# A change to a kernel

A Trainium2 kernel in Tile. Each change is traced through the code before it is run; then its result is given, and at the end why.

## The inputs

From the reference program:

~~~python
D_MODEL = 1024
BATCH = 1
SEQ = 1024
DEPTH = 1
CHUNK = 64
PLE_DIM = 256
D_FF = 2816
NORM_EPS = 1e-6
S5_WIDTH = 512
S5_GROUP = 16
S5_GROUPS = S5_WIDTH // S5_GROUP
S5_STATE = 64
S5_DT_MIN = 1e-3
S5_DT_MAX = 1e-1
HG_HEADS = 8
HG_EXPAND = 128
HG_WIDTH = HG_HEADS * HG_EXPAND
N_BRANCHES = 2
IN_SPLITS = (S5_WIDTH, HG_WIDTH, HG_WIDTH, HG_WIDTH, HG_WIDTH, D_MODEL, D_MODEL)
IN_COLS = S5_WIDTH + 4 * HG_WIDTH + N_BRANCHES * D_MODEL
kernel_name = 'hybrid_s5_hgrn2_macaron_block'
_first_inputs = setup_inputs
_narrow_inputs = setup_inputs
~~~

## The kernel

This version passes the check below. Parts that the changes do not touch are left out, as marked.

~~~python
import concourse.bass as bass
import concourse.tile as tile
from concourse import mybir
from concourse._compat import with_exitstack
F32 = mybir.dt.float32
F32R = mybir.dt.float32r
I32 = mybir.dt.int32
AF = mybir.ActivationFunctionType
ALU = mybir.AluOpType
P = 128
D = 1024
L = 1024
HALF = 512
KB = D // P
# ... lines 15 to 25 left out
SC = 16
HEADS = 8
HC = 128
NHC = L // HC
# ... lines 30 to 38 left out
class Weights:
    def __init__(self, tc, ctx, raw_bufs, hl_bufs):
        self.nc = tc.nc
        self.raw = ctx.enter_context(tc.tile_pool(name="wraw", bufs=raw_bufs))
        self.hl = ctx.enter_context(tc.tile_pool(name="whl", bufs=hl_bufs))
# ... lines 44 to 49 left out
    def _make(self, key, src):
        nc = self.nc
        raw = self.raw.tile([P, 1024], F32, tag="raw", name="wraw")
        nc.sync.dma_start(out=raw, in_=src)
        hi = self.hl.tile([P, 1024], F32R, tag="hi", name="whi")
        lo = self.hl.tile([P, 1024], F32R, tag="lo", name="wlo")
# ... lines 56 to 62 left out
    def get(self, key):
        while key not in self.made:
            assert len(self.made) < self.depth, key
            self._make(*self.order[self.pos])
            self.pos += 1
        return self.made[key]
    def done(self, *keys):
        for k in keys:
            del self.made[k]
        self.ahead()
class Block:
    def __init__(self, ctx, tc, io):
        self.tc = tc
        self.nc = nc = tc.nc
        self.io = io
        E = ctx.enter_context
        self.const = E(tc.tile_pool(name="const", bufs=1))
        self.ps = E(tc.tile_pool(name="ps", bufs=1, space=bass.MemoryType.PSUM))
        self.main = E(tc.tile_pool(name="main", bufs=1))
        self.dram = E(tc.tile_pool(name="dram", bufs=1, space=bass.MemoryType.DRAM))
        self.r1 = self.main.tile([P, 16, HALF], F32, name="r1")
        self.xh = self.main.tile([P, 16, HALF], F32R, name="xh")
        self.xl = self.main.tile([P, 16, HALF], F32R, name="xl")
        self.tmp = E(tc.tile_pool(name="tmp", bufs=8))
        self.w = Weights(tc, ctx, 3, 4)
        self.queue = []
        self.waiting = []
        c = self.const
        self.ones = c.tile([P, P], F32, name="ones")
        nc.vector.memset(self.ones, 1.0)
        self.rs = c.tile([P, 2, HALF], F32, name="rs")
        self.rst = c.tile([P, KB], F32, name="rst")
        self.gain = {}
    def load_consts(self):
        nc, c, io = self.nc, self.const, self.io
        for n in ["ffn1_norm", "mix_norm", "ffn2_norm", "ple_norm", "final_norm", "hg_out_norm"]:
            t = c.tile([P, KB], F32, name="g_" + n)
            nc.scalar.dma_start(out=t, in_=io[n])
            self.gain[n] = t
        self.ident = c.tile([P, P], F32, name="ident")
        nc.scalar.dma_start(out=self.ident, in_=io["c_ident"])
        self.masks = c.tile([P, 7, 64], F32, name="masks")
        nc.scalar.dma_start(out=self.masks, in_=io["c_mask"])
    def psum(self):
        return self.ps.tile([P, HALF], F32, tag="mm", name="mm", bufs=4)
    def aux(self):
        return self.ps.tile([P, HALF], F32, tag="aux", name="aux", bufs=4)
    def t(self):
        return self.tmp.tile([P, HALF], F32, tag="t", name="t")
    def tick(self):
        q = self.queue
        if q and isinstance(q[0], int):
            q[0] -= 1
# ... lines 116 to 122 stand in the diff
        for w in self.waiting:
            w[0] -= 1
        ready = [w for w in self.waiting if w[0] <= 0]
# ... lines 126 to 135 stand in the diff
    def split(self, i, src, lo_engine):
# ... lines 137 to 159 stand in the diff
        for k, x in blocks or [(k, k) for k in range(KB)]:
            c = slice(k * P, (k + 1) * P)
            i = 2 * x + h
            pairs.append((hi[:, c], lo[:, c], self.xh[:, i, :], self.xl[:, i, :]))
        self.mm3(ps, pairs, ticks=ticks)
        return ps
    def rsqrt_mean(self, out, ssum, n, tile=None):
        nc = self.nc
        tile = tile or self.t
        m, q, y = tile(), tile(), out
        nc.vector.tensor_scalar(out=m, in0=ssum, scalar1=1.0 / n, scalar2=EPS, op0=ALU.mult, op1=ALU.add)
        nc.vector.tensor_scalar(out=y.bitcast(I32), in0=m.bitcast(I32), scalar1=-0.5, scalar2=1597463007.0,
                                op0=ALU.mult, op1=ALU.add)
        for _ in range(3):
            nc.vector.tensor_tensor(out=q, in0=y, in1=y, op=ALU.mult)
            nc.vector.scalar_tensor_tensor(out=q, in0=q, scalar=-0.5, in1=m, op0=ALU.mult, op1=ALU.mult)
            nc.vector.scalar_tensor_tensor(out=y, in0=q, scalar=1.5, in1=y, op0=ALU.add, op1=ALU.mult)
    def sumsq_step(self, accs, j, h):
        nc = self.nc
        if j == 0:
            accs[h] = self.t()
            nc.scalar.activation(accs[h], self.hsrc(j, h), AF.Square)
        else:
            sq = self.t()
            nc.scalar.activation(sq, self.hsrc(j, h), AF.Square)
            nc.gpsimd.tensor_tensor(out=accs[h], in0=accs[h], in1=sq, op=ALU.add)
    def norm_rs(self, h, acc, out=None):
        ps = self.aux()
        self.nc.tensor.matmul(ps, self.ones, acc, start=True, stop=True)
        self.rsqrt_mean(self.rs[:, h, :], ps, D)
    def norm_x(self, j, h, gain):
        g = self.gain[gain][:, j:j + 1]
        i = 2 * j + h
        self.nc.scalar.activation(self.xh[:, i, :], self.hsrc(j, h), AF.Copy, scale=g)
        self.nc.vector.scalar_tensor_tensor(out=self.xl[:, i, :], in0=self.hsrc(j, h), scalar=g,
                                            in1=self.xh[:, i, :].bitcast(F32), op0=ALU.mult, op1=ALU.subtract)
    def units(self, unit, name, first=0, last=0, mid=None, end=None):
        def group(js):
            for h in range(2):
                for j in js:
                    unit(j, h)
                    if h:
                        self.w.done((name, j))
# ... lines 203 to 210 left out
    def ffn_plan(self, name):
        groups = [list(range(s, min(NF, s + GROUP))) for s in range(0, NF, GROUP)]
        io = self.io
        order = []
        for gi, g in enumerate(groups):
            for i, f in enumerate(g):
                order += [((name, "g", f), io[name + "_w_gate"][f]), ((name, "u", f), io[name + "_w_up"][f])]
                if gi and i == 0:
                    order += [((name, "d", q), io[name + "_w_down"][q]) for q in groups[gi - 1]]
        order += [((name, "d", f), io[name + "_w_down"][f]) for f in groups[-1]]
        self.w.plan(order)
        return groups
    def ffn(self, name, groups, apool, between=None, finish=None):
        nc, w = self.nc, self.w
        act = {}
        def gate_up(f, h):
            pg = self.proj((name, "g", f), h)
            pu = self.proj((name, "u", f), h)
            rs = self.rs[:, h, :]
            sg = self.t()
            nc.vector.tensor_tensor(out=sg, in0=pg, in1=rs, op=ALU.mult)
            nc.scalar.activation(sg, sg, AF.Silu)
            a = self.t()
            nc.vector.tensor_tensor(out=a, in0=pu, in1=rs, op=ALU.mult)
            nc.vector.tensor_tensor(out=a, in0=a, in1=sg, op=ALU.mult)
            ah, al = act[f]
            nc.scalar.activation(ah[:, h, :], a, AF.Copy)
            nc.vector.tensor_tensor(out=al[:, h, :], in0=a, in1=ah[:, h, :].bitcast(F32), op=ALU.subtract)
        def down(g, h, each=None):
            for j in range(KB):
                ps = self.psum()
                c = slice(j * P, (j + 1) * P)
                pairs = []
                for f in g:
                    hi, lo = w.get((name, "d", f))
                    pairs.append((hi[:, c], lo[:, c], act[f][0][:, h, :], act[f][1][:, h, :]))
                self.mm3(ps, pairs)
                dst = self.hsrc(j, h)
                nc.vector.scalar_tensor_tensor(out=dst, in0=ps, scalar=0.5, in1=dst, op0=ALU.mult, op1=ALU.add)
                if each:
                    each(j, h)
        for gi, g in enumerate(groups):
            for f in g:
                act[f] = (apool.tile([P, 2, HALF], F32R, tag="ah", name="ah"),
                          apool.tile([P, 2, HALF], F32R, tag="al", name="al"))
            for i, f in enumerate(g):
                for h in range(2):
                    gate_up(f, h)
                w.done((name, "g", f), (name, "u", f))
                if gi and i == 0:
# ... lines 261 to 268 stand in the diff
    def exp_small(self, pool, out, x, shape, tag):
        v = self.nc.vector
        n = pool.tile(shape, F32, name=tag + "n")
# ... lines 272 to 274 left out
        v.tensor_scalar(out=n, in0=r, scalar1=LOG2E, scalar2=MAGIC, op0=ALU.mult, op1=ALU.add)
        v.tensor_scalar(out=n, in0=n, scalar1=MAGIC, scalar2=None, op0=ALU.subtract)
        v.scalar_tensor_tensor(out=r, in0=n, scalar=-LN2_HI, in1=r, op0=ALU.mult, op1=ALU.add)
        v.scalar_tensor_tensor(out=r, in0=n, scalar=-LN2_LO, in1=r, op0=ALU.mult, op1=ALU.add)
        v.tensor_scalar(out=out, in0=r, scalar1=EXP_C[0], scalar2=EXP_C[1], op0=ALU.mult, op1=ALU.add)
        for c in EXP_C[2:]:
            v.tensor_tensor(out=out, in0=out, in1=r, op=ALU.mult)
            v.tensor_scalar(out=out, in0=out, scalar1=c, scalar2=None, op0=ALU.add)
        v.tensor_scalar(out=n1, in0=n, scalar1=0.5, scalar2=MAGIC, op0=ALU.mult, op1=ALU.add)
        v.tensor_scalar(out=n1, in0=n1, scalar1=MAGIC, scalar2=None, op0=ALU.subtract)
        v.tensor_tensor(out=n, in0=n, in1=n1, op=ALU.subtract)
        for e in (n1, n):
            v.tensor_scalar(out=e, in0=e, scalar1=127.0, scalar2=8388608.0, op0=ALU.add, op1=ALU.mult)
            v.tensor_copy(out=r.bitcast(I32), in_=e)
            v.tensor_tensor(out=out, in0=out, in1=r, op=ALU.mult)
    def lower_bound(self, p):
# ... lines 291 to 294 left out
        raw = p.tile([P, 2, HEADS], F32, name="lbraw")
        nc.sync.dma_start(out=raw, in_=self.io["hg_lower_bound"])
# ... lines 297 to 302 left out
        v.tensor_tensor(out=m, in0=e[:, 0, :], in1=e[:, 1, :], op=ALU.add)
        v.reciprocal(out=m, in_=m)
        v.tensor_tensor(out=self.lb, in0=e[:, 0, :], in1=m, op=ALU.mult)
        v.tensor_scalar(out=self.lb1, in0=self.lb, scalar1=-1.0, scalar2=1.0, op0=ALU.mult, op1=ALU.add)
    def cmul(self, pool, ore, oim, are, aim, bre, bim, shape):
# ... lines 308 to 315 left out
        v.tensor_tensor(out=oim, in0=oim, in1=t, op=ALU.add)
    def s5_params(self, pool):
        nc, io, c = self.nc, self.io, self.const
# ... lines 319 to 322 left out
        nc.sync.dma_start(out=lre, in_=io["s5_lam_re"])
        nc.sync.dma_start(out=lim, in_=io["s5_lam_im"])
        nc.sync.dma_start(out=a, in_=io["s5_log_dt"])
# ... lines 326 to 333 left out
        for out, shift in ((sn, 0.0), (cs, 0.25)):
            v.tensor_scalar(out=b, in0=a, scalar1=INV_2PI, scalar2=shift, op0=ALU.mult, op1=ALU.add)
            v.tensor_scalar(out=b, in0=b, scalar1=MAGIC, scalar2=MAGIC, op0=ALU.add, op1=ALU.subtract)
            v.tensor_copy(out=d, in_=a)
            for piece in TWO_PI:
                v.scalar_tensor_tensor(out=d, in0=b, scalar=-piece, in1=d, op0=ALU.mult, op1=ALU.add)
            if shift:
# ... lines 341 to 346 stand in the diff
        v.tensor_tensor(out=self.pim[1], in0=er, in1=sn, op=ALU.mult)
# ... lines 348 to 353 stand in the diff
        v.tensor_tensor(out=a, in0=a, in1=lre, op=ALU.max)
        v.tensor_scalar(out=b, in0=lim, scalar1=-1.0, scalar2=None, op0=ALU.mult)
        v.tensor_tensor(out=b, in0=b, in1=lim, op=ALU.max)
# ... lines 357 to 362 left out
        v.tensor_tensor(out=d, in0=d, in1=er, op=ALU.add)
# ... lines 364 to 384 left out
        nc.sync.dma_start(out=self.d5, in_=io["s5_d"])
# ... lines 386 to 388 left out
    def s5_mats(self, pool, b):
        nc, io = self.nc, self.io
# ... lines 391 to 395 left out
        for dst, n in ((c1, "s5_c1"), (c2, "s5_c2"), (b1, "s5_b1"), (b2, "s5_b2")):
            nc.sync.dma_start(out=dst, in_=io[n][:, gs, :])
# ... lines 398 to 428 left out
        ps = self.aux()
        for g in range(4):
            nc.tensor.transpose(ps[:, g * P:(g + 1) * P], pw[:, g, :, :].rearrange("p a b -> p (a b)"), self.ident)
        pt = self.t()
        nc.scalar.activation(pt, ps, AF.Copy)
        nc.sync.dma_start(out=self.pd[b], in_=pt.rearrange("p (g q) -> p g q", g=4))
        ps = self.aux()
# ... lines 436 to 438 left out
        kt = self.t()
        k4 = kt[0:GH, :].rearrange("p (g q) -> p g q", g=4)
        nc.scalar.activation(kt[0:GH, :], ps[0:GH, :], AF.Copy)
        dd = t("s5dd", [GH, 4, GH])
        v.tensor_tensor(out=dd, in0=self.d5[:, gs].unsqueeze(2).broadcast_to([GH, 4, GH]),
                        in1=self.ident[0:GH, 0:GH].unsqueeze(1).broadcast_to([GH, 4, GH]), op=ALU.mult)
        v.tensor_tensor(out=k4[:, :, 0:GH], in0=k4[:, :, 0:GH], in1=dd, op=ALU.add)
        nc.sync.dma_start(out=self.kd[:, gs, :], in_=k4)
    def s5_input(self):
# ... lines 448 to 450 left out
        for j in range(4):
            for h in range(2):
                ps = self.proj(("s5in", j), h)
                u = self.t()
                nc.vector.tensor_tensor(out=u.rearrange("p (s c) -> p c s", s=T5),
                                        in0=ps.rearrange("p (c s) -> p c s", s=T5),
                                        in1=self.rs[:, h, :].rearrange("p (c s) -> p c s", s=T5), op=ALU.mult)
                nc.sync.dma_start(out=self.su[j, :, :, h * HN:(h + 1) * HN],
                                  in_=u.rearrange("p (s c) -> p s c", s=T5))
            self.w.done(("s5in", j))
    def s5_steps(self, pool):
# ... lines 462 to 464 left out
        mm = self.r1[:, 8:16, :].rearrange("p b (g c) -> p (b g) c", g=4)
# ... lines 466 to 468 left out
        NS = NCH // SC
        r4 = xr.rearrange("p g (a i) -> p g a i", i=NS)
        i4 = xi.rearrange("p g (a i) -> p g a i", i=NS)
        steps = []
        def load():
            nc.gpsimd.memset(mm, 0.0)
            nc.vector.memset(xs[:, :, 0:1], 0.0)
            for s in range(T5):
                nc.sync.dma_start(out=u2[16 * s:16 * s + 16, :, :],
# ... lines 478 to 484 stand in the diff
            ps = self.aux()
            for g in range(4):
                nc.tensor.matmul(ps[:, g * P:(g + 1) * P], pt[:, g, :], u2[:, 4 * b + g, :], start=True, stop=True)
            p4 = ps.rearrange("p (a two c) -> p a two c", two=2, c=NCH)
            gp = slice(2 * b, 2 * b + 2)
            for gl in range(2):
                rows = slice(64 * gl, 64 * gl + 64)
                nc.scalar.activation(xr[rows, gp, :], p4[0:64, :, gl, :], AF.Copy)
                nc.scalar.activation(xi[rows, gp, :], p4[64:128, :, gl, :], AF.Copy)
        for b in range(8):
            steps.append(lambda b=b: feed(b))
        def madd(dre, dim, sre, sim, lre, lim, shape):
# ... lines 497 to 509 left out
            v.tensor_tensor(out=dre, in0=dre, in1=p1, op=ALU.add)
            v.tensor_tensor(out=dre, in0=dre, in1=p2, op=ALU.subtract)
            v.tensor_tensor(out=dim, in0=dim, in1=p3, op=ALU.add)
            v.tensor_tensor(out=dim, in0=dim, in1=p4, op=ALU.add)
        GP = G // 2
        def local(i):
            s = [P, GP, SC]
            bc = lambda x: x[:, 1, :].unsqueeze(2).broadcast_to(s)
# ... lines 518 to 530 stand in the diff
            bc = lambda x: x[:, i + 1, gs].unsqueeze(2).broadcast_to(s)
            madd(r4[:, gs, 1:, i], i4[:, gs, 1:, i], r4[:, gs, 0:SC - 1, NS - 1], i4[:, gs, 0:SC - 1, NS - 1],
                 bc(self.chr), bc(self.chi), s)
        def stack(b):
            gp = slice(2 * b, 2 * b + 2)
            x4 = xs.rearrange("p (a two) c -> p a two c", two=2)
            for gl in range(2):
                rows = slice(64 * gl, 64 * gl + 64)
                nc.scalar.activation(x4[0:64, gp, gl, 1:NCH], xr[rows, gp, 0:NCH - 1], AF.Copy)
                nc.scalar.activation(x4[64:128, gp, gl, 1:NCH], xi[rows, gp, 0:NCH - 1], AF.Copy)
        def outp(b):
            qt = pool.tile([P, 4, P], F32, tag="s5mat", name="s5qt", bufs=3)
            nc.sync.dma_start(out=qt, in_=self.qd[b])
            ps = self.aux()
            for g in range(4):
                o = ps[:, g * P:(g + 1) * P]
                nc.tensor.matmul(o, mm[:, 4 * b + g, :], u2[:, 4 * b + g, :], start=True, stop=False)
                nc.tensor.matmul(o, qt[:, g, :], xs[:, 4 * b + g, :], start=False, stop=True)
# ... lines 549 to 560 stand in the diff
                nc.sync.dma_start(out=self.sy.rearrange("j p s c -> (j p) s c")[:, s, :].rearrange(
                    "(g h) c -> h g c", h=GH), in_=u2[16 * s:16 * s + 16, :, :])
        steps.append(store)
        return steps
    def hg_setup(self, pool):
# ... lines 566 to 573 left out
        self.hsmall = pool.tile([P, HALF], F32, name="hsmall")
        self.hss = pool.tile([P, NHC], F32, name="hss")
        self.hrs = pool.tile([P, NHC], F32, name="hrs")
        self.small = pool
# ... lines 578 to 590 stand in the diff
        nc.scalar.activation(s1, z, AF.Sigmoid)
        nc.vector.tensor_scalar(out=self.hf[:, cols], in0=s1, scalar1=self.lb1[:, j:j + 1],
                                scalar2=self.lb[:, j:j + 1], op0=ALU.mult, op1=ALU.add)
        nc.scalar.activation(s2, z, AF.Sigmoid, scale=-1.0)
        nc.vector.tensor_scalar(out=self.hk[j % 2][:, cols], in0=s2, scalar1=self.lb1[:, j:j + 1],
# ... lines 596 to 602 stand in the diff
        nc.vector.tensor_tensor(out=self.hsrc(j, h), in0=s1, in1=z, op=ALU.mult)
    def hg_v(self, pr):
        nc = self.nc
        wa, wb = self.w.get(("va", pr)), self.w.get(("vb", pr))
        for t2 in range(NHC // 2):
            ps = self.psum()
            for q in range(2):
                tb = 2 * t2 + q
                h, o = tb // 4, (tb % 4) * P
                pairs = []
                for k in range(KB):
# ... lines 614 to 621 stand in the diff
                                     ps[:, q * 256:(q + 1) * 256], AF.Copy, scale=self.rst[:, tb:tb + 1])
    def hg_steps(self, j):
# ... lines 624 to 628 left out
        steps = []
        def level(li):
            h = LEVELS[li]
            nb = L // (2 * h)
            T = st["T"]
            for half in range(2):
                ps = self.aux()
                for c in range(4):
                    cc = slice((4 * half + c) * HC, (4 * half + c + 1) * HC)
                    nc.tensor.matmul(ps[:, c * HC:(c + 1) * HC], K[:, cc], Q[:, cc], start=True, stop=True)
                src = ps.rearrange("p (c b i) -> p c b i", c=4, i=2 * h)[:, :, :, h:2 * h]
                dst = self.hs[:, half * HALF:(half + 1) * HALF].rearrange(
                    "p (c b i) -> p c b i", c=4, i=2 * h)[:, :, :, h:2 * h]
                m = self.masks[:, li, :].bitcast(I32).rearrange("p (b i) -> p b i", i=h)
                m = m.unsqueeze(1).broadcast_to([P, 4, HC // (2 * h), h])
                v.copy_predicated(out=dst, mask=m, data=src)
            q3 = Q[:, 0:L].rearrange("p (b i) -> p b i", i=2 * h)[:, :, h:2 * h]
            k3 = K.rearrange("p (b i) -> p b i", i=2 * h)[:, :, 0:h]
            t3 = T[:, 0:2 * nb].rearrange("p (b two) -> p b two", two=2)
            te = t3[:, :, 0].unsqueeze(2).broadcast_to([P, nb, h])
            to = t3[:, :, 1].unsqueeze(2).broadcast_to([P, nb, h])
            v.tensor_tensor(out=q3, in0=q3, in1=te, op=ALU.mult)
            v.tensor_tensor(out=k3, in0=k3, in1=to, op=ALU.mult)
            if li == 0:
                T2 = self.t()
            elif li == 1:
                st["small"] = self.hsmall
                st["off"] = 0
            if li >= 1:
                T2 = st["small"][:, st["off"]:st["off"] + nb]
                st["off"] += nb
# ... lines 660 to 666 stand in the diff
                for c in range(4):
# ... lines 668 to 674 stand in the diff
                ps = self.aux()
                for c in range(4):
                    nc.tensor.matmul(ps[:, c * HC:(c + 1) * HC], self.hkt[:, 4 * half + c, :],
                                     self.hv[:, 4 * half + c, hd, :], start=True, stop=True)
                for c in range(4):
                    cc = 4 * half + c
                    o = ps[:, c * HC:(c + 1) * HC]
                    if cc == 0:
                        v.tensor_copy(out=self.hst[:, 1, :], in_=o)
# ... lines 684 to 690 stand in the diff
            for half in range(2):
                ps = self.aux()
                st["o"].append(ps)
                for c in range(4):
                    cc = 4 * half + c
                    cols = slice(cc * HC, (cc + 1) * HC)
                    o = ps[:, c * HC:(c + 1) * HC]
                    nc.tensor.matmul(o, self.hs[:, cols], self.hv[:, cc, hd, :], start=True, stop=cc == 0)
                    if cc:
                        nc.tensor.matmul(o, Q[:, cols], self.hst[:, cc, :], start=False, stop=True)
                if half == 0:
                    nc.tensor.matmul(ps[0:1, 0:HC], Q[:, L:L + 1], self.hst[:, NHC, :], start=True, stop=True)
                sq = self.t()
                nc.scalar.activation(sq, ps, AF.Square)
                v.reduce_sum(out=ss[:, 4 * half:4 * half + 4], in_=sq.rearrange("p (c v) -> p c v", c=4),
                             axis=mybir.AxisListType.X)
            rs = self.hrs
            self.rsqrt_mean(rs, ss, HC, lambda: self.small.tile([P, NHC], F32, tag="q", name="q", bufs=2))
            st["on"] = []
            for half in range(2):
                on = self.t()
                v.tensor_tensor(out=on.rearrange("p (c v) -> p c v", c=4),
# ... lines 713 to 719 stand in the diff
            for half in range(2):
                ps = self.aux()
                for c in range(4):
                    cc = slice(c * HC, (c + 1) * HC)
                    nc.tensor.transpose(ps[:, cc], st["on"][half][:, cc], self.ident)
                pieces = [(O[:, 0:HALF - 1], ps[:, 1:HALF]), (O[:, L - 1:L], ps[:, 0:1])] if half == 0 else [
                    (O[:, HALF - 1:L - 1], ps)]
                for o, p in pieces:
                    v.scalar_tensor_tensor(out=o, in0=p, scalar=g, in1=o, op0=ALU.mult, op1=ALU.mult)
        steps.append(back)
        return steps
    def mixer_plan(self):
        io = self.io
        o = [(("s5in", j), io["w_in"][j]) for j in range(4)]
        o += [(("ga", j), io["w_in"][36 + j]) for j in range(8)]
        o += [(("gb", j), io["w_in"][44 + j]) for j in range(8)]
        for pr in range(4):
            for j in (2 * pr, 2 * pr + 1):
                o += [(("q", j), io["w_in"][4 + j]), (("f", j), io["w_in"][12 + j]), (("gg", j), io["w_in"][28 + j])]
                if j == 2 * pr:
                    o += [(("va", pr), io["w_i"][2 * pr]), (("vb", pr), io["w_i"][2 * pr + 1])]
        o += [(("glu", j), io["s5_glu"][j]) for j in range(8)]
        o += [(("out", j), io["hg_w_out"][j]) for j in range(8)]
        o += [(("mrg", j), io["w_merge_out"][j]) for j in range(8)]
        self.w.plan(o)
    def rs_columns(self):
        nc = self.nc
        for h in range(2):
            ps = self.aux()
            for c in range(4):
                nc.tensor.transpose(ps[:, c * P:(c + 1) * P], self.rs[:, h, c * P:(c + 1) * P], self.ident)
            nc.vector.tensor_copy(out=self.rst[:, 4 * h:4 * h + 4],
                                  in_=ps.rearrange("p (c q) -> p c q", c=4)[:, :, 0])
    def mixer(self):
# ... lines 754 to 756 left out
        self.sa = self.dram.tile([8, 2, P, HALF], F32, name="sig_a")
        self.sb = self.dram.tile([8, 2, P, HALF], F32, name="sig_b")
        with self.tc.tile_pool(name="s5", bufs=1) as pool:
# ... lines 760 to 766 stand in the diff
                    nc.sync.dma_start(out=dst[j, h], in_=s)
                self.units(unit, n)
            self.flush()
        self.rs_columns()
        with self.tc.tile_pool(name="hg", bufs=1) as pool:
            self.hg_setup(pool)
            for j in range(HEADS):
                for key, fn in (("q", self.hg_q), ("f", self.hg_f), ("gg", self.hg_g)):
                    for h in range(2):
                        fn(j, h)
                        if key == "gg" and j == HEADS - 1:
                            self.glu_split(h)
# ... lines 779 to 786 stand in the diff
            self.glu()
            self.flush()
        return self.merge()
    def glu_load(self):
        self.yraw = []
        for j in range(4):
# ... lines 793 to 795 left out
            self.yraw.append(raw)
    def glu_split(self, h):
        nc = self.nc
        for j in range(4):
            hi, lo = self.xh[:, 2 * j + h, :], self.xl[:, 2 * j + h, :]
            hi3 = hi.rearrange("p (c s) -> p c s", s=T5)
            lo3 = lo.rearrange("p (c s) -> p c s", s=T5)
            for q in range(2):
                src = self.yraw[j][q].rearrange("p (s c) -> p c s", s=4)[:, h * 64:(h + 1) * 64, :]
                s = slice(4 * q, 4 * q + 4)
                nc.scalar.activation(hi3[:, :, s], src, AF.Copy)
                nc.vector.tensor_tensor(out=lo3[:, :, s], in0=src, in1=hi3[:, :, s].bitcast(F32), op=ALU.subtract)
    def glu(self):
        nc, w = self.nc, self.w
        v = nc.vector
        self.ma = self.dram.tile([8, 2, P, HALF], F32, name="mix_a")
# ... lines 812 to 819 stand in the diff
            v.tensor_tensor(out=s, in0=s, in1=sa, op=ALU.mult)
            nc.sync.dma_start(out=self.ma[j, h], in_=s)
# ... lines 822 to 825 left out
        self.units(unit, "glu", first=2, last=3, mid=lambda: (self.flush(), early(), self.out_split(0)))
# ... lines 827 to 831 left out
    def merge(self):
# ... lines 833 to 835 left out
        with self.tc.tile_pool(name="mx", bufs=1) as pool:
            mx = pool.tile([P, 16, HALF], F32, name="mx")
            def out(j, h):
# ... lines 839 to 841 left out
                ps = self.proj(("out", j), h, xmap)
                m = mx[:, 2 * j + h, :]
                v.tensor_tensor(out=m, in0=sb, in1=ps, op=ALU.mult)
                v.tensor_tensor(out=m, in0=m, in1=ma, op=ALU.add)
# ... lines 846 to 852 left out
            self.units(out, "out", first=2, last=2, mid=lambda: (reload(), mixed(0)))
            mixed(1)
        accs = [None, None]
        def unit(j, h):
            ps = self.proj(("mrg", j), h)
            d = self.hsrc(j, h)
            v.tensor_tensor(out=d, in0=d, in1=ps, op=ALU.add)
            self.sumsq_step(accs, j, h)
        def done(h):
            self.after(2 - h, lambda: self.norm_rs(h, accs[h]))
            for j in range(8):
                self.norm_x(j, h, "ffn2_norm")
        self.units(unit, "mrg", first=2, last=2, mid=lambda: done(0))
        done(1)
# ... lines 867 to 879 stand in the diff
            raw = self.w.raw.tile([P, 1024], F32, tag="raw", name="praw")
            nc.sync.dma_start(out=raw, in_=self.io["p"][k])
            nc.scalar.activation(self.ph[:, k, :], raw, AF.Copy)
            nc.vector.tensor_tensor(out=self.pl[:, k, :], in0=raw, in1=self.ph[:, k, :].bitcast(F32), op=ALU.subtract)
    def ple(self):
        nc, w = self.nc, self.w
        v = nc.vector
# ... lines 887 to 900 stand in the diff
                c = slice((2 * (j % 4) + k) * P, (2 * (j % 4) + k + 1) * P)
                pairs.append((whi[:, c], wlo[:, c], self.ph[:, k, cols], self.pl[:, k, cols]))
            self.mm3(ps, pairs)
            s = self.t()[:, 0:n]
            v.tensor_tensor(out=s, in0=pg, in1=self.rs[:, h, a:b], op=ALU.mult)
            nc.scalar.activation(s, s, AF.Sigmoid)
            v.tensor_tensor(out=s, in0=s, in1=ps, op=ALU.mult)
# ... lines 908 to 952 stand in the diff
    b = Block(ctx, tc, io)
    b.load_consts()
    g1 = b.ffn_plan("ffn1")
    b.w.get(("ffn1", "g", 0))
    for h in range(2):
        for j in range(KB):
            nc.sync.dma_start(out=b.hsrc(j, h), in_=io["x"][j, :, h * HALF:(h + 1) * HALF])
        if h == 0:
            b.w.get(("ffn1", "u", 0))
# ... lines 962 to 964 left out
    b.ple_plan()
    accs = [None, None]
# ... lines 967 to 974 stand in the diff
        def each(j, h):
            b.norm_x(j, h, gain)
            b.sumsq_step(accs, j, h)
# ... lines 978 to 992 stand in the diff
        b.ffn("ffn2", g2, apool, None, finish("ple_norm", False))
    with tc.tile_pool(name="ple", bufs=1) as pool:
        b.ple_load(pool)
        b.ple()
_INS = ["x", "p", "ffn1_norm", "ffn1_w_gate", "ffn1_w_up", "ffn1_w_down", "mix_norm", "w_in", "w_i",
        "s5_lam_re", "s5_lam_im", "s5_log_dt", "s5_b1", "s5_b2", "s5_c1", "s5_c2", "s5_d", "s5_glu",
        "hg_lower_bound", "hg_out_norm", "hg_w_out", "w_merge_out", "ffn2_norm", "ffn2_w_gate", "ffn2_w_up",
        "ffn2_w_down", "ple_norm", "ple_w_gate", "ple_w_proj", "final_norm", "c_ident", "c_mask"]
def layout(np, a):
# ... lines 1002 to 1005 left out
    def col(g):
        return c(g.reshape(-1, P).T)
    r = {"x": c(a["x"][0].T).reshape(KB, P, L), "p": c(a["p"][0, 0].T).reshape(2, P, L)}
    for f in ("ffn1", "ffn2"):
        r[f + "_w_gate"] = units(a[f + "_w_gate"][0])
        r[f + "_w_up"] = units(a[f + "_w_up"][0])
        r[f + "_w_down"] = c(a[f + "_w_down"][0]).reshape(NF, P, D)
    for n in ("ffn1_norm", "mix_norm", "hg_out_norm", "ffn2_norm", "ple_norm"):
        r[n] = col(a[n][0])
    r["final_norm"] = col(a["final_norm"])
# ... lines 1016 to 1030 left out
    gv, gg = units(a["s5_glu_val"][0]), units(a["s5_glu_gate"][0])
    r["s5_glu"] = c(np.concatenate([gv, gg], axis=2))
# ... lines 1033 to 1035 left out
    r["ple_w_gate"] = units(a["ple_w_gate"][0])
    wp = a["ple_w_proj"][0].reshape(2, P, 2, 4, P)
    r["ple_w_proj"] = c(wp.transpose(2, 1, 3, 0, 4)).reshape(2, P, 1024)
# ... lines 1039 to 1045 left out
def kernel(**inputs):
# ... lines 1047 to 1051 left out
    io, feed = {}, {}
    for n in _INS:
        a = np.ascontiguousarray(arrays[n])
        feed[f"in_{n}_dram"] = a
        io[n] = nc.dram_tensor(f"in_{n}_dram", a.shape, mybir.dt.from_np(a.dtype), kind="ExternalInput").ap()
    io["out"] = nc.dram_tensor("out_0_dram", (KB, P, L), F32, kind="ExternalOutput").ap()
# ... lines 1058 to 1062 left out
~~~

## The check

Each version is built for the chip and then run in the instruction-level simulator with its race detector on. The run must end, and the outputs must be finite and agree with the reference within bounds. A version can fail by a data race, a semaphore race, a deadlock, NaN or inf, wrong values, a read of memory that it has not written, or a refusal by the build. The simulator fills memory that was never written with NaN and refuses most reads of bytes that still belong to an earlier tile. Tile gives a tile its slot at its first write; tiles of one tag take their slots in the order in which the code first writes them, while other ready work may be reordered; a deadlock over slots is found when the kernel is built.

## Change 1, to the kernel above

~~~diff
--- before.py
+++ after.py
@@ -116,7 +116,9 @@
             if q[0] <= 0:
                 q.pop(0)
         elif q:
-            q.pop(0)()
+            f = q.pop(0)
+            if not isinstance(f, str):
+                f()
     def after(self, n, fn):
         self.waiting.append([n, fn])
     def passed(self):
@@ -126,10 +128,14 @@
         self.waiting = [w for w in self.waiting if w[0] > 0]
         for _, fn in ready:
             fn()
-    def flush(self):
+    def flush(self, upto=None):
+        if upto and upto not in self.queue:
+            return
         while self.queue:
             f = self.queue.pop(0)
-            if not isinstance(f, int):
+            if f == upto:
+                return
+            if callable(f):
                 f()
     def hsrc(self, j, h):
         return self.r1[:, 2 * j + h, :]
@@ -137,23 +143,17 @@
         self.nc.scalar.activation(self.xh[:, i, :], src, AF.Copy)
         lo_engine.tensor_tensor(out=self.xl[:, i, :], in0=src,
                                 in1=self.xh[:, i, :].bitcast(F32), op=ALU.subtract)
-    def mm3(self, ps, pairs, start=True, stop=True, ticks=False):
+    def mm3(self, ps, pairs, start=True, stop=True, ticks=0):
         nc = self.nc
         n = len(pairs)
-        for i, (ah, al, bh, bl) in enumerate(pairs):
-            nc.tensor.matmul(ps, ah, bh, start=start and i == 0, stop=False)
-        if ticks:
-            self.tick()
-        for i, (ah, al, bh, bl) in enumerate(pairs):
-            nc.tensor.matmul(ps, ah, bl, start=False, stop=False)
-        if ticks:
-            self.tick()
-        for i, (ah, al, bh, bl) in enumerate(pairs):
-            nc.tensor.matmul(ps, al, bh, start=False, stop=stop and i == n - 1)
-        if ticks:
-            self.tick()
+        for p in range(3):
+            for i, (ah, al, bh, bl) in enumerate(pairs):
+                nc.tensor.matmul(ps, al if p == 2 else ah, bl if p == 1 else bh, start=start and p == 0 and i == 0,
+                                 stop=stop and p == 2 and i == n - 1)
+                if ticks and (i + 1) % ticks == 0:
+                    self.tick()
         self.passed()
-    def proj(self, key, h, blocks=None, ticks=False):
+    def proj(self, key, h, blocks=None, ticks=0):
         hi, lo = self.w.get(key)
         ps = self.psum()
         pairs = []
@@ -261,8 +261,8 @@
                     for h in range(2):
                         down(groups[gi - 1], h)
                     w.done(*[(name, "d", q) for q in groups[gi - 1]])
-            if between:
-                between(gi)
+                if between:
+                    between(f)
         for h in range(2):
             down(groups[-1], h, finish)
         w.done(*[(name, "d", q) for q in groups[-1]])
@@ -341,6 +341,7 @@
                 v.tensor_scalar(out=d, in0=d, scalar1=1.5707963267948966, scalar2=None, op0=ALU.add)
             v.tensor_scalar(out=d, in0=d, scalar1=3.1415925, scalar2=-3.1415925, op0=ALU.min, op1=ALU.max)
             nc.scalar.activation(out, d, AF.Sin)
+        yield
         self.pre = [None] + [tl("s5pr%d" % i) for i in range(1, T5 + 1)]
         self.pim = [None] + [tl("s5pi%d" % i) for i in range(1, T5 + 1)]
         v.tensor_tensor(out=self.pre[1], in0=er, in1=cs, op=ALU.mult)
@@ -348,6 +349,7 @@
         for i in range(2, T5 + 1):
             self.cmul(pool, self.pre[i], self.pim[i], self.pre[i // 2], self.pim[i // 2],
                       self.pre[i - i // 2], self.pim[i - i // 2], SH)
+        yield
         wr, wi = tl("s5wr"), tl("s5wi")
         sc, nr, ni = tl("s5sc"), tl("s5nr"), tl("s5ni")
         v.tensor_scalar(out=a, in0=lre, scalar1=-1.0, scalar2=None, op0=ALU.mult)
@@ -478,7 +480,7 @@
                                   in_=self.su.rearrange("j p s c -> (j p) s c")[:, s, :].rearrange(
                                       "(g h) c -> h g c", h=GH))
                 nc.sync.dma_start(out=mm[16 * s:16 * s + 16, :, 16 * s:P], in_=self.kd[:, :, 0:P - 16 * s])
-        steps += [load, 10]
+        steps += [load, 24]
         def feed(b):
             pt = pool.tile([P, 4, P], F32, tag="s5mat", name="s5pt", bufs=3)
             nc.sync.dma_start(out=pt, in_=self.pd[b])
@@ -518,13 +520,13 @@
             madd(r4[:, :, :, i], i4[:, :, :, i], r4[:, :, :, i - 1], i4[:, :, :, i - 1],
                  bc(self.chr), bc(self.chi), s)
         for i in range(1, NS):
-            steps += [lambda i=i: local(i), 1]
+            steps += [lambda i=i: local(i), 3]
         def carry(a0, a1):
             for a in range(a0, a1):
                 madd(r4[:, :, a, NS - 1], i4[:, :, a, NS - 1], r4[:, :, a - 1, NS - 1], i4[:, :, a - 1, NS - 1],
                      self.chr[:, NS, :], self.chi[:, NS, :], [P, GP])
         for a in range(1, SC, 5):
-            steps += [lambda a=a: carry(a, min(SC, a + 5)), 2]
+            steps += [lambda a=a: carry(a, min(SC, a + 5)), 6]
         def spread(g0, i):
             s = [P, 8, SC - 1]
             gs = slice(g0, g0 + 8)
@@ -549,12 +551,12 @@
             nc.scalar.activation(self.r1[:, b, :], ps, AF.Gelu_apprx_tanh)
         for g0 in (0, 8):
             for i in range(NS - 1):
-                steps.append(lambda g0=g0, i=i: spread(g0, i))
+                steps += [lambda g0=g0, i=i: spread(g0, i), 1]
             for b in range(g0 // 2, g0 // 2 + 4):
                 steps.append(lambda b=b: stack(b))
-        steps.append(3)
+        steps.append(6)
         for b in range(8):
-            steps.append(lambda b=b: outp(b))
+            steps += [lambda b=b: outp(b), 1]
         def store():
             self.sy = self.dram.tile([4, P, T5, NCH], F32, name="s5y_d")
             for s in range(T5):
@@ -578,13 +580,13 @@
         nc.vector.memset(self.hs, 0.0)
         for q in self.hq:
             nc.vector.memset(q, 0.0)
-    def hg_q(self, j, h, ticks=True):
-        ps = self.proj(("q", j), h, ticks=ticks)
+    def hg_q(self, j, h):
+        ps = self.proj(("q", j), h, ticks=4)
         self.nc.vector.scalar_tensor_tensor(out=self.hq[j % 2][:, 1 + h * HALF:1 + (h + 1) * HALF], in0=ps,
                                             scalar=QSCALE, in1=self.rs[:, h, :], op0=ALU.mult, op1=ALU.mult)
     def hg_f(self, j, h):
         nc = self.nc
-        ps = self.proj(("f", j), h, ticks=True)
+        ps = self.proj(("f", j), h, ticks=4)
         cols = slice(h * HALF, (h + 1) * HALF)
         z, s1, s2 = self.t(), self.t(), self.t()
         nc.vector.tensor_tensor(out=z, in0=ps, in1=self.rs[:, h, :], op=ALU.mult)
@@ -596,7 +598,7 @@
                                 scalar2=None, op0=ALU.mult)
     def hg_g(self, j, h):
         nc = self.nc
-        ps = self.proj(("gg", j), h, ticks=True)
+        ps = self.proj(("gg", j), h, ticks=4)
         z, s1 = self.t(), self.t()
         nc.vector.tensor_tensor(out=z, in0=ps, in1=self.rs[:, h, :], op=ALU.mult)
         nc.scalar.activation(s1, z, AF.Sigmoid)
@@ -614,8 +616,7 @@
                     hi, lo = (wa, wb)[k // 4]
                     c = slice((k % 4) * 256, (k % 4) * 256 + 256)
                     pairs.append((self.xh[:, 2 * k + h, o:o + P], self.xl[:, 2 * k + h, o:o + P], hi[:, c], lo[:, c]))
-                self.mm3(ps[:, q * 256:(q + 1) * 256], pairs)
-                self.tick()
+                self.mm3(ps[:, q * 256:(q + 1) * 256], pairs, ticks=8)
             for q in range(2):
                 tb = 2 * t2 + q
                 nc.scalar.activation(self.hv[:, tb, :, :].rearrange("p b c -> p (b c)"),
@@ -660,7 +661,7 @@
             v.tensor_tensor(out=T2[:, 0:nb], in0=t3[:, :, 0], in1=t3[:, :, 1], op=ALU.mult)
             st["T"] = T2
         for li in range(7):
-            steps.append(lambda li=li: level(li))
+            steps += [lambda li=li: level(li), 2]
         def kt():
             for half in range(2):
                 ps = self.aux()
@@ -668,7 +669,7 @@
                     cc = slice((4 * half + c) * HC, (4 * half + c + 1) * HC)
                     nc.tensor.transpose(ps[:, c * HC:(c + 1) * HC], K[:, cc], self.ident)
                 nc.scalar.activation(self.hkt[:, 4 * half:4 * half + 4, :].rearrange("p a b -> p (a b)"), ps, AF.Copy)
-        steps.append(kt)
+        steps += [kt, 2]
         def state():
             T = st["T"]
             for half in range(2):
@@ -684,7 +685,7 @@
                     else:
                         v.scalar_tensor_tensor(out=self.hst[:, cc + 1, :], in0=self.hst[:, cc, :],
                                                scalar=T[:, cc:cc + 1], in1=o, op0=ALU.mult, op1=ALU.add)
-        steps.append(state)
+        steps += [state, 3]
         def outp():
             st["o"] = []
             ss = self.hss
@@ -713,7 +714,7 @@
                                 in0=st["o"][half].rearrange("p (c v) -> p c v", c=4),
                                 in1=rs[:, 4 * half:4 * half + 4].unsqueeze(2).broadcast_to([P, 4, HC]), op=ALU.mult)
                 st["on"].append(on)
-        steps += [outp, 1]
+        steps += [outp, "v%d" % j, 6]
         def back():
             O = self.r1[:, 2 * j:2 * j + 2, :].rearrange("p a b -> p (a b)")
             g = self.gain["hg_out_norm"][:, j:j + 1]
@@ -760,7 +761,7 @@
             self.queue = self.s5_steps(pool)
             for n, dst in (("ga", self.sa), ("gb", self.sb)):
                 def unit(j, h):
-                    ps = self.proj((n, j), h, ticks=True)
+                    ps = self.proj((n, j), h, ticks=4)
                     s = self.t()
                     v.tensor_tensor(out=s, in0=ps, in1=self.rs[:, h, :], op=ALU.mult)
                     nc.scalar.activation(s, s, AF.Sigmoid)
@@ -779,8 +780,9 @@
                     w.done((key, j))
                     if key == "f" and j == HEADS - 1:
                         self.glu_load()
-                self.flush()
-                self.queue = self.hg_steps(j)
+                if j % 2 == 0:
+                    self.flush("v%d" % (j - 1))
+                self.queue += self.hg_steps(j)
                 if j % 2 == 0:
                     self.hg_v(j // 2)
                     w.done(("va", j // 2), ("vb", j // 2))
@@ -812,8 +814,8 @@
         def unit(j, h):
             sa = self.t()
             nc.sync.dma_start(out=sa, in_=self.sa[j, h])
-            pv = self.proj(("glu", j), h, [(k, k) for k in range(4)], ticks=True)
-            pg = self.proj(("glu", j), h, [(4 + k, k) for k in range(4)], ticks=True)
+            pv = self.proj(("glu", j), h, [(k, k) for k in range(4)], ticks=4)
+            pg = self.proj(("glu", j), h, [(4 + k, k) for k in range(4)], ticks=4)
             s = self.t()
             nc.scalar.activation(s, pg, AF.Sigmoid)
             v.tensor_tensor(out=s, in0=s, in1=pv, op=ALU.mult)
@@ -867,13 +869,16 @@
     def ple_plan(self):
         io = self.io
         o = []
-        for j in range(8):
-            if j % 4 == 0:
-                o.append((("proj", j // 4), io["ple_w_proj"][j // 4]))
-            o.append((("ple", j), io["ple_w_gate"][j]))
+        for r in range(2):
+            for j in range(8):
+                if j % 4 == 0:
+                    o.append((("proj", r, j // 4), io["ple_w_proj"][j // 4]))
+                o.append((("ple", r, j), io["ple_w_gate"][j]))
         self.w.plan(o)
     def ple_load(self, pool):
         nc = self.nc
+        self.ple_pool = pool
+        self.accs = pool.tile([P, 2, HALF], F32, name="accs")
         self.ph = pool.tile([P, 2, L], F32R, name="ph")
         self.pl = pool.tile([P, 2, L], F32R, name="pl")
         for k in range(2):
@@ -887,14 +892,14 @@
         io = self.io
         accs = {}
         pieces = [(0, 0, HALF), (1, 0, 256), (1, 256, HALF)]
-        def unit(j, piece):
-            h, a, b = pieces[piece] if isinstance(piece, int) else piece
+        def unit(r, j, piece):
+            h, a, b = pieces[piece]
             n = b - a
-            whi, wlo = w.get(("proj", j // 4))
+            whi, wlo = w.get(("proj", r, j // 4))
+            hi, lo = w.get(("ple", r, j))
             pg, ps = self.psum()[:, 0:n], self.psum()[:, 0:n]
-            hi, lo = w.get(("ple", j))
             self.mm3(pg, [(hi[:, k * P:(k + 1) * P], lo[:, k * P:(k + 1) * P],
-                           self.xh[:, 2 * k + h, a:b], self.xl[:, 2 * k + h, a:b]) for k in range(KB)])
+                           self.xh[:, 2 * k + h, a:b], self.xl[:, 2 * k + h, a:b]) for k in range(KB)], ticks=8)
             cols = slice(h * HALF + a, h * HALF + b)
             pairs = []
             for k in range(2):
@@ -908,45 +913,55 @@
             d = self.hsrc(j, h)[:, a:b]
             v.tensor_tensor(out=d, in0=d, in1=s, op=ALU.add)
             if j == 0:
-                if h not in accs:
-                    accs[h] = self.t()
-                nc.scalar.activation(accs[h][:, a:b], d, AF.Square)
+                accs[piece] = self.accs[:, h, a:b]
+                nc.scalar.activation(accs[piece], d, AF.Square)
             else:
                 sq = self.t()[:, 0:n]
                 nc.scalar.activation(sq, d, AF.Square)
-                e = nc.gpsimd if j < 6 else v
-                e.tensor_tensor(out=accs[h][:, a:b], in0=accs[h][:, a:b], in1=sq, op=ALU.add)
+                e = v if j == 7 else nc.gpsimd
+                e.tensor_tensor(out=accs[piece], in0=accs[piece], in1=sq, op=ALU.add)
         def final(piece):
             h, a, b = pieces[piece]
             n = b - a
-            ps = self.aux()[:, 0:n]
-            nc.tensor.matmul(ps, self.ones, accs[h][:, a:b], start=True, stop=True)
-            rs = self.t()[:, 0:n]
-            self.rsqrt_mean(rs, ps, D, lambda: self.t()[:, 0:n])
-            g = self.gain["final_norm"]
-            for j in range(KB):
+            nb = n // P
+            rs = self.ple_pool.tile([P, n], F32, name="frs")
+            def factors():
+                ps = self.aux()
+                for c in range(nb):
+                    nc.tensor.matmul(ps[:, c:c + 1], accs[piece][:, c * P:(c + 1) * P], self.ones[:, 0:1],
+                                     start=True, stop=True)
+                tiny = lambda: self.ple_pool.tile([P, nb], F32, name="fq")
+                col = tiny()
+                self.rsqrt_mean(col, ps[:, 0:nb], D, tiny)
+                ps = self.aux()
+                for c in range(nb):
+                    dg = self.t()[:, 0:P]
+                    v.tensor_scalar(out=dg, in0=self.ident, scalar1=col[:, c:c + 1], scalar2=None, op0=ALU.mult)
+                    nc.tensor.matmul(ps[:, c * P:(c + 1) * P], self.ones, dg, start=True, stop=True)
+                nc.scalar.activation(rs, ps[:, 0:n], AF.Copy)
+            def apply(j):
+                g = self.gain["final_norm"][:, j:j + 1]
                 o = self.t()[:, 0:n]
                 d = self.hsrc(j, h)[:, a:b]
-                if j % 3 == 2:
-                    nc.scalar.activation(d, d, AF.Copy, scale=g[:, j:j + 1])
+                if j % 4 == 1:
+                    nc.scalar.activation(d, d, AF.Copy, scale=g)
                     nc.gpsimd.tensor_tensor(out=o, in0=d, in1=rs, op=ALU.mult)
                 else:
-                    v.scalar_tensor_tensor(out=o, in0=d, scalar=g[:, j:j + 1], in1=rs, op0=ALU.mult, op1=ALU.mult)
+                    v.scalar_tensor_tensor(out=o, in0=d, scalar=g, in1=rs, op0=ALU.mult, op1=ALU.mult)
                 nc.sync.dma_start(out=io["out"][j, :, h * HALF + a:h * HALF + b], in_=o)
-        last = 3
-        for j in range(8 - last):
-            unit(j, (0, 0, HALF))
-            unit(j, (1, 0, HALF))
-            w.done(("ple", j))
-            if j == 3:
-                w.done(("proj", 0))
-        for piece in range(3):
-            for j in range(8 - last, 8):
-                unit(j, piece)
-                if j == 8 - last and piece:
-                    final(piece - 1)
-        final(2)
-        w.done(("proj", 1), *[("ple", j) for j in range(8 - last, 8)])
+            return [factors] + [lambda j=j: apply(j) for j in range(KB)]
+        for r, ps in ((0, (0, 1)), (1, (2,))):
+            if r:
+                self.queue = [2] + final(0) + final(1)
+            for j in range(8):
+                for piece in ps:
+                    unit(r, j, piece)
+                w.done(("ple", r, j))
+                if j % 4 == 3:
+                    w.done(("proj", r, j // 4))
+        self.flush()
+        for f in final(2):
+            f()
 @with_exitstack
 def tile_block(ctx, tc, io):
     nc = tc.nc
@@ -967,8 +982,9 @@
     for h in range(2):
         for j in range(KB):
             b.norm_x(j, h, "ffn1_norm")
+        for j in range(KB):
             b.sumsq_step(accs, j, h)
-        b.after(1 + h, lambda h=h: b.norm_rs(h, accs[h]))
+        b.after(1 + 2 * h, lambda h=h: b.norm_rs(h, accs[h]))
     b.hd = b.dram.tile([8, 2, P, HALF], F32, name="h_spill")
     def finish(gain, spill):
         accs = [None, None]
@@ -978,15 +994,17 @@
             if spill:
                 nc.sync.dma_start(out=b.hd[j, h], in_=b.hsrc(j, h))
             if j == KB - 1:
-                b.after(5 if h == 0 else 1, lambda: b.norm_rs(h, accs[h]))
+                b.after(5 if h == 0 else 2, lambda: b.norm_rs(h, accs[h]))
         return each
     with tc.tile_pool(name="prm", bufs=1) as prm, tc.tile_pool(name="act", bufs=4) as apool:
-        def between(gi):
-            if gi == 1:
+        params = b.s5_params(prm)
+        def between(f):
+            if f == 1:
                 b.lower_bound(prm)
-                b.s5_params(prm)
-            elif 2 <= gi < 10:
-                b.s5_mats(prm, gi - 2)
+            elif 2 <= f < 5:
+                next(params, None)
+            elif f >= 6 and f % 2 == 0 and f < 22:
+                b.s5_mats(prm, f // 2 - 3)
         b.ffn("ffn1", g1, apool, between, finish("mix_norm", True))
     b.mixer()
     with tc.tile_pool(name="act2", bufs=4) as apool:
~~~

### Trace

1. The diff, in order.
 - `tick`, `flush`: the queue may hold strings; `flush(upto)` stops at a marker.
 - `mm3`, `proj`: `ticks` becomes a count, with one tick per `ticks` matmuls of a pass; three passes share one loop.
 - `ffn`: `between` moves inside the loop over `f`.
 - `s5_params`: becomes a generator with two `yield`s.
 - `s5_steps` and `hg_steps`: delays change; `"v%d"` marker after `outp`.
 - `hg_q`, `hg_f`, `hg_g`, `hg_v`, `glu`: tick counts of 4 or 8.
 - `mixer`: the full flush becomes a flush up to `"v%d"` on even `j`; the queue is appended to.
 - `ple_plan`, `ple_load`, `ple`: weights planned twice; new tile `accs`; new tiles `frs` and `fq` in the `ple` pool; `final` split into `factors` and `apply`.
 - `tile_block`: `after` counts, the order of norm and squares, `between(f)`.

2. `mm3` with 8 pairs and `ticks=4`. Pass 0 uses `ah, bh` with start at i = 0; pass 1 uses `ah, bl`; pass 2 uses `al, bh` with stop at i = 7. Products and flags match the removed loops. Can a tick inside an open group disturb its bank? The steps take `aux` tiles, the group a `psum()` tile, and two live PSUM tiles never share a bank. In `hg_v` the two q groups share one tile but run one after the other. Closed.

3. `flush`: with `upto` None, `f == None` is false for every entry, and `callable(f)` skips ints and strings. At j = 0 `"v-1"` is absent, so it returns. `tick` tests int first, and pops a string without calling it. Closed.

4. `between(f)`: f = 1 runs `lower_bound`. f = 2, 3, 4 advance the generator: to the first yield, to the second, to the end. Then f = 6, 8, ..., 20 give b = 0 to 7. The powers `self.pre` and everything after the second yield exist before `s5_mats` at f = 6. All 8 blocks are built, since f reaches 20 and the weight loop has f up to NF - 1. The value of NF is left out, but the bound `f < 22` fits D_FF / 128 = 22. Closed.

5. Head pipeline: are `hq[j % 2]` and `hk[j % 2]` rewritten before the queued reader is emitted? Each head's six projections give 3 × 2 = 6 ticks each, so 36. A head's printed steps take 7 × 3 for levels, 3 for `kt`, 4 for `state`, 1 for `outp`, 1 for the marker, 6 and 1 for `back`: about 37. `hg_v` gives 4 × 2 × 3 = 24 ticks.
 - j = 0 steps: 24 + 36 = 60 ticks before j = 2 starts; done.
 - j = 1 steps: 36 ticks during head 2, then `flush("v1")` forces `outp`; only `6, back` may remain before head 3 rewrites `hq[1]`.
 - j = 2 steps: at most 7 + 37 against 60 ticks.
 `back` reads only `st["on"]`, `r1` and the gain. The two `on` tiles stay in tag "t" for 7 ticks while `hg_f` and `hg_g` take 3 and 2 of 8 slots; no writer queued before `back` needs more than the pool gives. `hv` is rewritten in `hg_v` only after the marker, so `outp` of the odd head has read it. Closed.

6. `ple` plan order is `proj, ple0..3, proj, ple4..7` for each r; `unit` gets proj first and then ple, and `done` releases in the same sequence. `accs` columns are written at j = 0 by ScalarE before any add. Piece 1 of `apply` alters columns 0 to 256 of h = 1, and the r = 1 units alter 256 to 512: disjoint. Closed.

7. `factors` arithmetic: `lhsT` is a 128 by 128 block of `accs`, `rhs` is `ones[:, 0:1]`, so output row m is the column sum for token m. The diagonal times ones gives `col[n]` on all partitions. Each start clears the bank's bits but not its data, as the Trainium skill's PSUM page states, and every group is a single matmul. Values close.

8. Now the slots of `tiny`:
 `tiny = lambda: self.ple_pool.tile([P, nb], F32, name="fq")`, with `ple_pool` opened as `tile_pool(name="ple", bufs=1)`. No `tag` and no `bufs` are given. How are untagged tiles keyed? Tiles of one tag share `bufs` slots, and the default is the tile's name. The code bears this out: `load_consts` uses one variable `t` for six live gains in a `bufs=1` pool, separated only by `name="g_" + n`; `exp_small` forms `name=tag + "n"`. The older small call in `hg_steps` wrote `tag="q", ... bufs=2`, exactly the two temporaries it needs. So every `fq` shares one slot.

9. Running `factors` for piece 0, nb = 4: `col = tiny()`, then `rsqrt_mean(col, ps[:, 0:nb], D, tiny)` does `m, q, y = tile(), tile(), out`. Three `fq` tiles, one slot.
 - First write: `tensor_scalar(out=m, ...)`. m takes the slot.
 - Second: `tensor_scalar(out=y.bitcast(I32), in0=m.bitcast(I32), ...)` is the first write of `col`. It needs the slot, which is free only after m's last reader.
 - m's readers include this very instruction and `scalar_tensor_tensor(out=q, in0=q, scalar=-0.5, in1=m, ...)` in each of three trips, all depending on y.
 So `col` waits for m, and m's release waits for `col`. Could reordering help? Every remaining reader of m depends on the blocked write. It does not close.

10. `frs`: piece 1's `rs` is first written after all of piece 0's `apply` entries in queue order, so one slot suffices there; size is the maximum, 512 columns. No cycle.

11. Weighing: steps 2 to 7 and 10 close. Step 9 is a cycle independent of schedule, provided a name serves as the tag, and it is met while slots are allotted in the build. The forecast is a deadlock over the `fq` slot; the residual doubt is the untagged key.

Verdict before the run: it deadlocks (chance of passing: 10 in 100).

### Result

The version deadlocked.

~~~text
DeadlockException: Deadlock detected!
Tile fq_18920 (needed by I-18924, InstTensorScalarPtr from kernel.py::171) is waiting for a slot of tag 'fq' (without tag= or offset=, a tile's tag is its name) of pool 'ple' (bufs=1); all of that tag's slots are held by fq_18921.
Tile whi_19074 (needed by I-19076, InstActivation from kernel.py::56) is waiting for a slot of tag 'hi' of pool 'whl' (bufs=4); all of that tag's slots are held by whi_18705, whi_18883, whi_18962, whi_19018.
Tile mm_19022 (needed by I-19024, InstMatmult from kernel.py::151) is waiting for a slot of tag 'mm' (without tag= or offset=, a tile's tag is its name) of pool 'ps' (bufs=4); all of that tag's slots are held by mm_18889, mm_18890, mm_18966, mm_18967.
Tile wraw_19211 (needed by I-19212, InstDMACopy from kernel.py::53) is waiting for a slot of tag 'raw' of pool 'wraw' (bufs=3); all of that tag's slots are held by wraw_19072, wraw_19149, wraw_19155.
If the tiles on a line above must be live at the same time, raise bufs= for their tag or give some of them another tag.
  line 1076, in kernel: with tile.TileContext(nc) as tc:
~~~

## Trying a fix

Step 9 found this fault. The message's `fq_18920`, needed by `InstTensorScalarPtr` at line 171, is `col`, and `fq_18921`, holding the only slot, is `m`. The `whi`, `mm` and `wraw` lines are waits queued up behind it. `m`, `col` and `q` are live together, so `fq` needs three slots.

~~~diff
--- before.py
+++ after.py
@@ -931,5 +931,5 @@
                     nc.tensor.matmul(ps[:, c:c + 1], accs[piece][:, c * P:(c + 1) * P], self.ones[:, 0:1],
                                      start=True, stop=True)
-                tiny = lambda: self.ple_pool.tile([P, nb], F32, name="fq")
+                tiny = lambda: self.ple_pool.tile([P, nb], F32, tag="fq", name="fq", bufs=3)
                 col = tiny()
                 self.rsqrt_mean(col, ps[:, 0:nb], D, tiny)
~~~

`m`, `col` and `q` each get a slot, so no first write waits on its own result. A later `factors` waits only for reads emitted earlier, and `frs` likewise waits for earlier `apply` entries. Two more slots of at most 16 bytes of data per partition should fit. The risk left is a value or race fault elsewhere in the large change; the counts of ticks and of `after` recounted from the printed lines hold. Chance of passing: 88 in 100.

The patched version passed the check.

The run confirms that three `fq` slots let the build end and that the results agree in the simulator; the patched version was not run on a chip. It tests no smaller count and does not show why the `whi`, `mm` and `wraw` tiles waited. The patch cures the fault for the check and gives up no part of the change. `frs` keeps one slot, so the copy into piece 1's `rs`, the last instruction of its `factors`, still waits for piece 0's `apply` reads.

## Why change 1 failed

The rule that decides the case is that a tile without `tag=` or `offset=` has its name as its tag. The message states it, and `load_consts`, with its distinct `name="g_" + n`, agrees.

Before the change the final norm drew its temporaries with `self.t()[:, 0:n]` from tag "t", which has eight slots, so `rsqrt_mean` could hold all its tiles at once.

On a chip. The build stops while the instructions are being ordered, so no program exists and nothing reaches a chip.

The trace in hindsight. The forecast was right. Step 9 decided it, resting on step 8's inference about untagged names, which the message confirms; its doubt is settled.

Step 5 has a false phrase: "`flush("v1")` forces `outp`". From an empty queue, levels take 21 ticks, `kt` 3 and `state` 4, so `outp` goes on tick 29 and the marker on tick 30. Head 2's projections give 36 ticks, so the marker is already gone, `flush` returns at once, and only `back` remains. The step also says that `back` reads only `st["on"]`, `r1` and the gain, but its transposes read the constant `self.ident` too. The step's conclusion still holds.

Step 6 is wrong that `done` releases in the planned sequence: each `proj` entry is planned before its four `ple` entries, but `w.done(("proj", r, j // 4))` comes after the fourth of them. The patched version keeps that order and passes, so it does no harm.

Step 4 leans on NF, whose definition is left out. Step 10 holds: the patched version leaves `frs` with one slot and passes.

To carry over. When a helper that allocates several tiles is handed a factory with one fixed name and neither a tag nor a `bufs` of its own, count the tiles live together in that call against the pool's `bufs`, and check whether the write that waits for a slot reads the tile holding it, or whether a later read of that tile depends on this write.
